# A change to a kernel

A Trainium2 kernel in raw Bass. Each change is traced through the code before it is run; then its result is given, and at the end why.

## The inputs

From the reference program:

~~~python
D_MODEL = 1024
BATCH = 1
SEQ = 512
DEPTH = 1
SB_HEADS = 8
SB_HEAD_DIM = 64
SB_WIDTH = SB_HEADS * SB_HEAD_DIM
SB_BLOCK = 128
GDN_HEADS = 4
GDN_HEAD_DIM = 128
GDN_WIDTH = GDN_HEADS * GDN_HEAD_DIM
GDN_CONV = 4
GDN_CHUNK = 64
D_MIX = SB_WIDTH + GDN_WIDTH
D_IN = 3 * SB_WIDTH + 4 * GDN_WIDTH + 2 * GDN_HEADS
PEER_HEADS = 8
PEER_NKEYS = 128
PEER_EXPERTS = PEER_NKEYS * PEER_NKEYS
PEER_DKEY = 256
PEER_HALF = PEER_DKEY // 2
PEER_TOPK = 16
PEER_TOKEN_BLOCK = 128
EPS = 1e-6
kernel_name = 'hybrid_stickbreak_gdn_peer'
_drawn_inputs = setup_inputs
def setup_inputs(seed: int = 0) -> dict:
    key = jax.random.key(seed)
    ks = jax.random.split(key, 17)
    f32 = jnp.float32
    L = DEPTH
    def nrm(k, shape, scale):
        return jax.random.normal(k, shape, f32) * scale
    def gain(k, shape):
        return 1.0 + 0.02 * jax.random.normal(k, shape, f32)
    dt = jnp.exp(jax.random.uniform(ks[8], (L, GDN_HEADS), f32, math.log(1e-3), math.log(1e-1)))
    return {
        'x': jax.random.normal(ks[0], (BATCH, SEQ, D_MODEL), f32),
        'norm1_g': gain(ks[1], (L, D_MODEL)),
        'w_in': nrm(ks[2], (L, D_MODEL, D_IN), D_MODEL ** -0.5),
        'sb_q_norm_g': gain(ks[3], (L, SB_HEAD_DIM)),
        'sb_k_norm_g': gain(ks[4], (L, SB_HEAD_DIM)),
        'sb_out_norm_g': gain(ks[5], (L, SB_HEAD_DIM)),
        'gdn_conv_w': nrm(ks[6], (L, GDN_CONV, 3 * GDN_WIDTH), GDN_CONV ** -0.5),
        'gdn_a_log': jnp.log(jax.random.uniform(ks[7], (L, GDN_HEADS), f32, 1.0, 16.0)),
        'gdn_dt_bias': dt + jnp.log(-jnp.expm1(-dt)),
        'gdn_out_norm_g': gain(ks[9], (L, GDN_HEAD_DIM)),
        'w_out': nrm(ks[10], (L, D_MIX, D_MODEL), D_MIX ** -0.5),
        'norm2_g': gain(ks[11], (L, D_MODEL)),
        'peer_w_q': nrm(ks[12], (L, D_MODEL, PEER_HEADS * PEER_DKEY), D_MODEL ** -0.5),
        'peer_keys1': nrm(ks[13], (L, PEER_HEADS, PEER_NKEYS, PEER_HALF), PEER_HALF ** -0.5),
        'peer_keys2': nrm(ks[14], (L, PEER_HEADS, PEER_NKEYS, PEER_HALF), PEER_HALF ** -0.5),
        'peer_u': nrm(ks[15], (L, PEER_EXPERTS, D_MODEL), D_MODEL ** -0.5),
        'peer_v': nrm(ks[16], (L, PEER_EXPERTS, D_MODEL), PEER_TOPK ** -0.5),
    }
def setup_inputs(seed=0):
    import zlib
    import numpy as np
    out = dict(_drawn_inputs(seed))
    spreads = {}
    factors = {'sb_q_norm_g': 5.552,
     'sb_k_norm_g': 6.448,
     'sb_out_norm_g': 3.399,
     'gdn_out_norm_g': 15.256,
     'norm2_g': 13.034}
    for name, (base, spread) in spreads.items():
        noise = np.random.default_rng([zlib.crc32(name.encode()), seed]).standard_normal(out[name].shape)
        drawn = base * np.exp(spread * noise) if base else spread * noise
        out[name] = __import__('jax').numpy.asarray(drawn.astype(out[name].dtype))
    for name, factor in factors.items():
        out[name] = (out[name] * factor).astype(out[name].dtype)
    return out
~~~

## The kernel

This version passes the check below. Parts that the changes do not touch are left out, as marked.

~~~python
import math
from contextlib import ExitStack
import concourse.bass as bass
from concourse import mybir
ALU = mybir.AluOpType
ACT = mybir.ActivationFunctionType
AX = mybir.AxisListType
F32 = mybir.dt.float32
I32 = mybir.dt.int32
U32 = mybir.dt.uint32
P = 128
D = 1024
T = 512
NT = T // P
DC = D // P
SBH, SBD = 8, 64
SBW = SBH * SBD
GH, GD = 4, 128
GW = GH * GD
CONV = 4
EPS = 1e-6
COL_GQ, COL_Z = 3 * SBW, 3 * SBW + 3 * GW
COL_AB = COL_Z + GW
PH, NKEYS, HALF, TOPK = 8, 128, 128, 16
KEY_BITS = 7
NS = 2 * PH
SEL = PH * TOPK
NEG = -1.0e30
LOWEST = -3.0e38
NL = 7
KB = 256
GT = 2
NG = NT // GT
TG = GT * P
BLOCK_COL = {"gq": COL_GQ, "gk": COL_GQ + GW, "gv": COL_GQ + 2 * GW, "z": COL_Z,
             "sq": 0, "sk": SBW, "sv": 2 * SBW}
CHANNELS = ("gq", "gk", "gv")
BY_TOKENS = ("z", "sk", "sq", "sv")
DHALF = DC // 2
BLOCKS = [["gk", "gq", "gv", "z", "sk", "sq", "sv"], ["sk", "sq", "sv", "gk", "gq", "gv", "z"]]
WCOLS = 256
NBLK = 2 * len(BLOCKS[0])
NUNIT = 2 * NBLK
WRING = [3, 2]
AT_ONCE = [4, 2, 1, 1]
def step_heads(t, i):
    n = AT_ONCE[t]
    return [i % 2 + 2 * (hh + n * (i // 2)) for hh in range(n)]
UH = 2
UK = UH * TOPK
NQ = P // UK
LAG = UK + 4
UNITS = NT * PH // UH
ZG, ZW = 36, 32
CHOOSE_AT, CHOOSE_EVERY = SEL - 20, 14
LINKS = 13
def link_places():
    at = {}
    first = {(i, h): (i - 1) * SEL + CHOOSE_AT + CHOOSE_EVERY * h for i in range(1, NT) for h in range(PH)}
    first.update({(0, h): 24 + CHOOSE_EVERY * (h - 3) for h in range(3, PH)})
    first[0, 2] = 9
    for choice, n in first.items():
        for link in range(LINKS):
            at.setdefault(n + link, []).append(choice + (link,))
    for link in range(LINKS):
        at.setdefault(1 + link // 2, []).append((0, 1, link))
    return at
LINK_AT = link_places()
CHOICES = [(0, 0)] + sorted({choice[:2] for links in LINK_AT.values() for choice in links})
SOFT_BEFORE = 8
WEIGH_BEFORE, WEIGH_AFTER = [UK - 4, UK - 3, UK - 2], [1, 2, 3]
PAIRS = 9 * UK
QUAD = 4
QUADS = (NT * SEL - PAIRS) // QUAD
QUAD_ROWS = 9
SINGLE = NT * SEL - QUAD
LATE = NT * SEL - 8
HEAD_SOFT = 6
SOFT = {UK * (k + 1) - SOFT_BEFORE: k for k in range(PAIRS // UK)}
def consumed():
    count, out = 0, {}
    for n in range(NT * SEL + LAG):
        k, j = divmod(n - LAG, UK)
        if 0 <= k < PAIRS // UK and j % NQ == NQ - 1:
            for jj in range(j - NQ + 1, j + 1):
                count += 1
                out["v", k * UK + jj] = count
        q = (n - QUAD_ROWS - PAIRS) // QUAD
        if (n - QUAD_ROWS) % QUAD == 0 and 0 <= q < QUADS:
            for j in range(QUAD):
                count += 1
                out["pair", PAIRS + QUAD * q + j] = count
    return out
CONSUMED = consumed()
PAIR_KB = [130 + 8 * a for a in range(9)] + [48 + 8 * a for a in range(4)] + [16 + 8 * a for a in range(4)] + [203]
def pair_slots():
    free = {}
    for a in range(5):
        free[13 + a] = max(CONSUMED["v", n] for n in range(PAIRS) if n % 10 in (2 * a, 2 * a + 1))
    out, turns = {}, [0] * len(PAIR_KB)
    for n in range(PAIRS, NT * SEL):
        p = n - PAIRS
        slot = p if p < 13 else min(free, key=free.get)
        turns[slot] += 1
        out[n] = slot, turns[slot], free.get(slot, 0)
        free[slot] = CONSUMED["pair", n]
    return out
PAIR_AT = pair_slots()
def spread(main, extra):
    out, j = [], 0
    for i, m in enumerate(main):
        out.append(m)
        want = len(extra) * (i + 1) // len(main)
        out += extra[j:want]
        j = want
    return out
def unit(g, u):
    b, k = divmod(u, 2)
    return BLOCKS[g][b // 2], b % 2, k
def is_rest(g, u):
    name, part, _ = unit(g, u)
    return name in BY_TOKENS and part == 1
def unit_of(g, name, part, k):
    return 4 * BLOCKS[g].index(name) + 2 * part + k
def inverse(t):
    return [("bc", t, 0), ("kk", t, 0)] + [(kind, t, lv) for lv in range(NL) for kind in ("x", "y")]
def recur(t):
    return [("nw", t, 0), ("vn", t, 0), ("os", t, 0), ("st", t, 0), ("on", t, 0)]
def stick(tiles, ahead):
    steps = [(t, i) for t in tiles for i in range(SBH // AT_ONCE[t])]
    out = []
    for k in range(len(steps) + ahead + 1):
        for kind, behind in (("z", 0), ("r", ahead), ("o", ahead + 1), ("sp", 1)):
            if 0 <= k - behind < len(steps):
                out.append((kind,) + steps[k - behind])
    return out
STICKS = [step[1:] for tiles in ([0, 1], [2, 3]) for step in stick(tiles, 2) if step[0] == "z"]
def route(t):
    return [[("h2T", t, 0)], [("h2T", t, 1)], [("q", t, 0)], [("qt", t, 0), ("q", t, 1)], [("s", t, 0), ("qt", t, 1), ("q", t, 2)],
            [("s", t, 1), ("qt", t, 2), ("q", t, 3)], [("s", t, 2), ("qt", t, 3)], [("s", t, 3)]]
ROUTE = [0, 1, 4, 8, 12, 16, 20, 23]
def by_tokens(t, i):
    return t > 0 or i > 1
def first_group():
    after = {0: [("ga", 0, 0)], 1: [("silu", 0, 0), ("ga", 0, 1)], 4: [("silu", 0, 3), ("sqr", 0, 0)],
             5: [("ss", 0, 0), ("silu", 0, 4), ("ga", 0, 2)], 8: [("silu", 0, 7), ("sqr", 0, 1)],
             9: [("ss", 0, 1), ("silu", 0, 8)],
             10: [("silu", 0, 9), ("qk", 0, 0), ("qk", 1, 0)], 13: [("mv", 0, 0)], 14: [("mv", 1, 0), ("mk", 0, 0)],
             15: [("mk", 1, 0)], 18: [("sn", 0, 1)], 19: [("sn", 1, 1)], 20: [("sback", 0, 1)],
             21: [("sback", 1, 1)], 22: [("sn", 0, 0)], 23: [("sn", 1, 0)], 24: [("sback", 0, 0)], 25: [("sback", 1, 0)]}
# ... lines 151 to 171 left out
ON_AT = 2
HELD = {("st", 1, 0): 0, ("on", 1, 0): ON_AT, ("add", 1, 0): 9, ("add", 1, 1): 9, ("n2", 1, 0): 9}
LAST_QUERIES = {26: [("q", 0, 3)], 28: [("qt", 0, 3)], 29: [("s", 0, 3)], 33: [("q", 1, 2)], 34: [("qt", 1, 2)],
# ... lines 175 to 192 left out
SCALE_AT, BEGIN = 32, 40
DELTA = 143
LEVELS = DELTA + 8
RECUR = LEVELS + 4 * NL
MIXED = RECUR + 20
END = MIXED + 14
# ... lines 199 to 231 left out
    kind, t, i = step
# ... lines 233 to 237 left out
    if kind in ("kk", "x", "mk", "nw", "os") or kind == "mix" and t < GT:
        return [a]
    if kind in ("qk", "y", "mv", "vn", "st"):
# ... lines 241 to 247 left out
    if kind in ("q1", "s1"):
# ... lines 249 to 251 left out
    if kind in ("h2T", "q", "qt", "s"):
# ... lines 253 to 255 left out
    if kind in ("mix", "wo") or kind == "sback" and t >= GT:
        return [2 + turn % 2]
    if kind in ("ht", "rb", "proj", "ss", "sback") or kind == "ga" and i != 1:
        return [turn % 4 if t == 0 or kind == "sback" else 2 + turn % 2]
    return []
def layer_kernel(nc, x, norm1_g, w_in, w_ab, sb_q_norm_g, sb_k_norm_g, sb_out_norm_g, gdn_conv_w, gdn_a_log,
# ... lines 262 to 267 left out
    BEFORE, AT = first_group(), places()
    ORDER = BEFORE + [step for n in sorted(AT) for step in AT[n]]
# ... lines 270 to 278 left out
    BEFORE_USES = {b: max(n for step, (bb, n) in USE.items() if bb == b) for b in range(8)}
    UNITS_DONE = [step for step in ORDER if step[0] == "proj" and unit(step[1], step[2])[0] in CHANNELS]
    NORMED = [step for step in ORDER if step[0] == "sn"]
    HALVED = [step[1:] for step in ORDER if step[0] == "proj" and unit(*step[1:])[0] in BY_TOKENS and unit(*step[1:])[1:] == (0, 1)]
    with ExitStack() as ctx:
        def sb(name, shape, dt=F32):
            return ctx.enter_context(nc.sbuf_tensor(name, shape, dt))
        def sem(name):
            return ctx.enter_context(nc.semaphore(name))
        arena = sb("arena", [P, 211 * KB])
        def at(kb, *shape):
            n = math.prod(shape)
            o = int(kb * KB)
            v = arena[:, o:o + n]
            if len(shape) == 2:
                v = v.rearrange("p (a b) -> p a b", a=shape[0])
            elif len(shape) == 3:
                v = v.rearrange("p (a b c) -> p a b c", a=shape[0], b=shape[1])
            return v
        xs = at(0, NT, D)
        S = at(189, GH, P)
# ... lines 300 to 330 left out
        def of_tiles(i0, i1, i2, i3):
            return [at(k, GH, P) for k in (i0, i1, i2, i3)]
# ... lines 333 to 341 left out
        w_q_h = [[at(k + 4 * c, NS * HALF // 2) for c in range(DC)] for k in (16, 138)]
        w_q_s = [at(138 + 8 * c, NS * HALF) for c in range(DC)]
        keysT = at(130, NS, NKEYS)
        UB, VB = 8, 10
# ... lines 346 to 348 left out
        FIRST = 10
        first_row = [at(k, D) for k in (8, 12, 80, 84, 174, 122, 126, 170, 178, 182)]
        EARLY, EARLY_AT = 8, 29
        zrows = [at(80, UK * ZG), at(84.5, UK * ZG)]
        eid = [at(89 + 0.5 * i, SEL).bitcast(U32) for i in range(2)]
        gates = [at(90 + 0.5 * i, SEL) for i in range(2)]
        dots, gel, wt = (at(91 + 0.5 * i, SEL) for i in range(3))
# ... lines 356 to 359 left out
        best, esum, erec = (at(94.5 + i * 0.0625, TOPK) for i in (0, 3, 4))
# ... lines 361 to 368 left out
        diag_w = [at(106 + 2 * i, QUAD, P) for i in range(2)]
        quad_w = [at(94.8125 + 0.0625 * i, QUAD) for i in range(2)]
        qs = [at(110, NS, P), at(122, NS, P)]
        h2T = [at(k, DC, P) for k in (118, 182, 118, 118)]
        iota = sb("iota", [P, TOPK], U32)
        ident = sb("ident", [P, P])
# ... lines 375 to 391 left out
        psum = ctx.enter_context(nc.psum_tensor("psum", [P, 8, 512], F32))
# ... lines 393 to 404 left out
        s = {n: sem(n) for n in (
            "ident_rdy", "consts", "g1_in", "par_in", "wab_in", "wout_in", "wo_part", "wq_in", "keys_in", "g2_in",
            "halved", "xss_rdy", "eps_rdy", "x0_rdy", "root_rdy", "diag_rdy", "conv_done", "silu_done", "gsq_rdy", "rs_rdy", "gate_dve", "gate_act",
            "sq_rdy", "snorm", "qd_rdy", "decT_add", "dec_rdy", "s_rdy", "on_rdy", "osq_rdy", "osum_rdy", "oroot_rdy", "nsum_rdy", "nroot_rdy", "osn_rdy",
            "l_rdy", "sp_rdy", "r_ps",
            "h2_half", "h2p_rdy", "e_out", "u_free", "v_free",
            "eight", "linked", "weighed", "gel_rdy", "z_clear", "e_head", "recip", "gel4", "scaled", "spread", "last_spread", "y_half", "y_out", "late_added", "last_out", "stored")}
        def filled(kind, t, i=0, slot=0):
            b, n = USE[kind, t, i, slot]
            return bank_full[b], n
        def read(kind, t, i=0, slot=0):
            b, n = USE[kind, t, i, slot]
            return bank_read[b], n
        def bank_for(kind, t, i=0, slot=0):
            return bank[USE[kind, t, i, slot][0]]
        def heads(v):
            return v.rearrange("p (h i) -> p h i", h=GH)
        def half_of(v, lv, second):
            return v.rearrange("p (n two z) -> p n two z", two=2, z=1 << lv)[:, :, second]
        def halves_of(v, lv, second):
            return v.rearrange("p h (n two z) -> p (h n) two z", two=2, z=1 << lv)[:, :, second]
        def linked(t, h, link):
            return s["linked"], CHOICES.index((t, h)) * LINKS + link + 1
        def turned(g, dc):
            return read("ht", g, dc if g else dc // 2)
        def of(g):
            return slice(g * GT, (g + 1) * GT)
        def u_place(n):
            if n >= PAIRS:
                slot, turn_, _ = PAIR_AT[n]
                return pair_row[slot][:, 0:D], pair_in[slot], turn_
            if n < FIRST:
                return first_row[n], first_in[n], 1
            return u_row[(n - FIRST) % UB], u_in[(n - FIRST) % UB], (n - FIRST) // UB + 1
        def v_place(n):
            return v_row[n % VB], v_in[n % VB], n // VB + 1, CONSUMED["v", n - VB] if n >= VB else 0
        def unit_rows(j):
            group, place = j % NQ, j // NQ
            return group, place, group * (UK // NQ) + place
# ... lines 444 to 452 left out
        def _(sp):
            def w_block(g, b):
                block_ = BLOCK_COL[BLOCKS[g][b // 2]] // WCOLS + b % 2
                slot = b % WRING[g]
                if b >= WRING[g]:
                    last = 2 * (b - WRING[g]) + 1
                    if unit(g, last)[0] in BY_TOKENS and not is_rest(g, last):
                        sp.wait_ge(s["halved"], HALVED.index((g, last)) + 1)
                    else:
                        sp.wait_ge(*filled("proj", g, last))
                sp.dma_start(wbuf[g][slot], w_in[block_]).then_inc(w_block_in[g][slot], 16)
# ... lines 464 to 531 left out
            def tri(dst, src, op, base, cm, step, fill):
                return pool.affine_select(out=dst, in_=src, compare_op=op, fill=fill, base=base,
                                          pattern=[[step, P]], channel_multiplier=cm)
# ... lines 535 to 595 left out
            def gather_v(k, j):
                n = k * UK + j
                at_ = unit_rows(j)[2]
                if j == 0:
                    pool.wait_ge(*linked(k * UH // PH, k * UH % PH + UH - 1, 12))
                row, landed, _, free = v_place(n)
                if free > 0:
                    pool.wait_ge(s["v_free"], free)
                pool.indirect_dma_start(row, None, v_d,
                                        bass.IndirectOffsetOnAxis(ap=eidT[k % (2 * PH // UH)][:, at_:at_ + 1], axis=0)
                                        ).then_inc(landed, 16)
# ... lines 607 to 644 left out
        def _(pe):
            def claim(kind, t, i=0, slot=0):
                b, n = USE[kind, t, i, slot]
                if n > 1:
                    pe.wait_ge(bank_read[b], n - 1)
                return bank[b]
# ... lines 651 to 830 left out
            def step_(kind, t, i):
# ... lines 832 to 904 left out
                elif kind == "h2T":
                    ps = claim("h2T", t, i)
                    pe.wait_ge(s["h2_half"], 2 * t + i + 1)
                    for c in range(4):
                        mm = pe.transpose(ps[:, c * P:(c + 1) * P], h2[t][:, (4 * i + c) * P:(4 * i + c + 1) * P], ident[:])
                    mm.then_inc(filled("h2T", t, i)[0], 1)
                elif kind == "q":
                    ps = claim("q", t, i)
                    if i == 0:
                        for a in range(2):
                            pe.wait_ge(*read("h2T", t, a))
                    if i % 2 == 0:
                        pe.wait_ge(s["wq_in"], 16 * DC * (3 if t >= GT else 1 + i // 2))
# ... lines 918 to 928 left out
                elif kind == "q1":
                    ps = claim("q1", 0, i)
                    if i == 0:
                        for a in range(2):
                            pe.wait_ge(*read("h2T", 0, a))
                        pe.wait_ge(s["wq_in"], 16 * DC)
                    for j in range(2 * i, 2 * i + 2):
                        for c in range(DC):
                            mm = pe.matmul(ps[:, j * P:(j + 1) * P], w_q_h[0][c][:, j * HALF:(j + 1) * HALF], h2T[0][:, c],
                                           start=c == 0, stop=c == DC - 1)
                    mm.then_inc(filled("q1", 0, i)[0], 1)
                elif kind == "s1":
                    ps = claim("s1", 0, i)
                    pe.wait_ge(*read("q1", 0, i))
                    pe.wait_ge(s["keys_in"], 16)
                    for j in range(2 * i, 2 * i + 2):
                        mm = pe.matmul(ps[:, j * NKEYS:(j + 1) * NKEYS], qs[0][:, j], keysT[:, j], start=True, stop=True)
                    mm.then_inc(filled("s1", 0, i)[0], 1)
                elif kind == "qt":
                    ps = claim("qt", t, i)
                    pe.wait_ge(*read("q", t, i))
                    for j in range(4):
                        mm = pe.transpose(ps[:, j * P:(j + 1) * P], qs[t % 2][:, 4 * i + j], ident[:])
# ... lines 952 to 961 left out
            def load_y(i):
                if 0 < i < NT - 1:
                    pe.wait_ge(s["y_out"], 2 * i)
                else:
                    for b in y_bank[i]:
                        pe.wait_ge(bank_read[b], BEFORE_USES[b])
                for half in range(2):
                    pe.wait_ge(*read("wo", i, half))
                    pe.matmul(bank[y_bank[i][half]], ident[:] if i == NT - 1 else swap, xs[:, i, half * 512:(half + 1) * 512], start=True,
                              stop=False, skip_group_check=True)
            def rows(k, j):
                if j == 0:
                    pe.wait_ge(s["weighed"], 6 * (k + 1))
                last = k % (SEL // UK) == SEL // UK - 1 and j + NQ == UK
                for half, jj in [(half, jj) for half in range(2) for jj in range(j, j + NQ)]:
# ... lines 977 to 985 left out
                                   start=False, stop=last, skip_group_check=True)
                    if half:
                        mm.then_inc(s["v_free"], 1)
                    elif last and jj == j + NQ - 1:
                        mm.then_inc(s["y_half"], 1)
            def quad_rows(q):
                if q < QUADS - 1:
                    pe.wait_ge(s["spread"], q + 1)
                for j in range(QUAD):
                    n = PAIRS + QUAD * q + j
                    if q == QUADS - 1:
                        pe.wait_ge(s["last_spread"], j + 1)
                    i, c = divmod(n, SEL)
                    if n >= SINGLE:
                        pe.wait_ge(last_in[n - SINGLE], 16)
                    row = pair_row[PAIR_AT[n][0]]
                    for half in range(2 if n < LATE else 1):
                        mm = pe.matmul(bank[y_bank[i][half]], diag_w[q % 2][:, j], row[:, D + half * 512:D + (half + 1) * 512],
                                       start=False, stop=c == SEL - 1 or half == 1 and n == LATE - 1, skip_group_check=True)
                        if half == 0 and c == SEL - 1 and n < LATE:
                            mm.then_inc(s["y_half"], 1)
                    mm.then_inc(s["v_free"], 1)
            pe.wait_ge(s["ident_rdy"], 1)
            for step in BEFORE:
                step_(*step)
            for n in range(NT * SEL + LAG):
# ... lines 1012 to 1025 left out
        def _(act):
            def gate_steps(g, i):
                tiles = of(g)
                if i == 1:
                    act.wait_ge(s["par_in"], 16 * len(pars))
                    act.preload_act_table_set("natural_log_exp_and_others")
                    if g == 0:
# ... lines 1033 to 1065 left out
            def silu(g, u):
                name, part, k = unit(g, u)
                n = UNITS_DONE.index(("proj", g, u))
                act.wait_ge(s["conv_done"], n + 1)
                dst = {"gk": gkT, "gq": gqT, "gv": gvT}[name][g][:, 2 * part + k]
                act.activation(dst, conv[g][n % 2], ACT.Silu).then_inc(s["silu_done"], 1)
# ... lines 1072 to 1098 left out
            def step_(kind, t, i):
# ... lines 1100 to 1154 left out
                elif kind == "bc":
                    act.wait_ge(*filled("bc", t))
                    if t == 3:
                        for i in range(SBH // AT_ONCE[3]):
                            act.wait_ge(*filled("o", 3, i))
                    act.activation(qdT[t], heads(bank_for("bc", t)), ACT.Exp).then_inc(s["qd_rdy"], 1)
                    act.wait_ge(*read("bc", t))
                    for h in range(GH):
# ... lines 1163 to 1178 left out
                elif kind in ("nw", "vn"):
                    act.wait_ge(*filled(kind, t))
                    act.copy((nwT if kind == "nw" else nv)[t], heads(bank_for(kind, t))).then_inc(read(kind, t)[0], 1)
                elif kind == "os":
                    act.wait_ge(*filled("os", t))
                    if t == 3:
                        act.wait_ge(s["on_rdy"], 3)
                    act.activation(og_sq[t], bank_for("os", t), ACT.Square)
                    act.copy(og[g][:, t % GT], bank_for("os", t)).then_inc(read("os", t)[0], 1)
                elif kind == "osn":
                    act.drain()
                    act.activation(osb_sq[t], osb[g] if t >= GT else osb[g][:, t], ACT.Square).then_inc(s["osq_rdy"], 1)
                    if t < GT:
                        act.wait_ge(s["osum_rdy"], t + 1)
                        act.activation(oroot, st[:, 1, 0:GH + SBH], ACT.Ln)
                        act.drain()
                        act.activation(oroot, oroot, ACT.Exp, scale=-0.5).then_inc(s["oroot_rdy"], 1)
                elif kind == "n2" and t < GT:
                    act.wait_ge(s["nsum_rdy"], t + 1)
                    act.activation(nroot, st[:, 1, 0:1], ACT.Ln)
                    act.drain()
                    act.activation(nroot, nroot, ACT.Exp, scale=-0.5).then_inc(s["nroot_rdy"], 1)
                elif kind == "mix":
                    act.wait_ge(*filled("mix", t, i))
# ... lines 1203 to 1207 left out
                elif kind == "h2T":
                    act.wait_ge(*filled("h2T", t, i))
                    if t == 1 and i == 0:
                        act.wait_ge(s["u_free"], FIRST)
                    elif t and i == 0:
                        act.wait_ge(*filled("q", t - 1, 3))
                    act.copy(h2T[t][:, 4 * i:4 * i + 4], heads(bank_for("h2T", t, i))).then_inc(read("h2T", t, i)[0], 1)
                elif kind == "q":
                    act.wait_ge(*filled("q", t, i))
                    if t >= 2:
                        act.wait_ge(*linked(t - 2, PH - 1, 3))
                    elif t == 1 and i == 0:
                        act.wait_ge(s["u_free"], 7)
                    act.copy(qs[t % 2][:, 4 * i:4 * i + 4], heads(bank_for("q", t, i))).then_inc(read("q", t, i)[0], 1)
                elif kind in ("q1", "s1"):
                    act.wait_ge(*filled(kind, 0, i))
                    two = slice(2 * i, 2 * i + 2)
                    act.copy(qs[0][:, two], heads(bank_for(kind, 0, i))[:, two]).then_inc(read(kind, 0, i)[0], 1)
                    if kind == "s1" and i == 0:
                        load_h2(0)
                elif kind == "qt":
                    act.wait_ge(*filled("qt", t, i))
                    act.copy(qs[t % 2][:, 4 * i:4 * i + 4], heads(bank_for("qt", t, i))).then_inc(read("qt", t, i)[0], 1)
                elif kind == "s":
                    act.wait_ge(*filled("s", t, i))
                    act.copy(qs[t % 2][:, 4 * i:4 * i + 4], heads(bank_for("s", t, i))).then_inc(read("s", t, i)[0], 1)
            def soft(k):
                v = gates[k * UK // SEL % 2][:, k * UK % SEL:k * UK % SEL + UK]
                act.wait_ge(*linked(k * UH // PH, k * UH % PH + UH - 1, 7))
                act.activation(v, v, ACT.Exp).then_inc(s["e_out"], 1)
            def finish(i):
                for half in range(2):
                    if half:
                        act.wait_ge(s["v_free"], SEL * (i + 1))
                    else:
                        act.wait_ge(s["y_half"], i + 1)
                    act.copy(xs[:, i, half * 512:(half + 1) * 512], bank[y_bank[i][half]]).then_inc(s["y_out"], 1)
            def load_h2(i):
                act.wait_ge(s["h2_half"], 2 * i + 2)
                if 0 < i < NT - 1:
                    act.wait_ge(s["u_free"], i * SEL)
                else:
                    for b in (4, 5) if i == 0 else (0, 1):
                        act.wait_ge(bank_read[b], BEFORE_USES[b])
                for half in range(2):
                    ins = act.copy(h2p[i][:, half * 512:(half + 1) * 512], h2[i][:, half * 512:(half + 1) * 512])
                ins.then_inc(s["h2p_rdy"], 1)
            def gelu(k):
                c = slice(k % (SEL // UK) * UK, (k % (SEL // UK) + 1) * UK)
                act.wait_ge(s["u_free"], (k + 1) * UK)
                act.activation(gel[:, c], dots[:, c], ACT.Gelu).then_inc(s["gel_rdy"], 1)
            def soft_head(hp):
                i, c = divmod(PAIRS + TOPK * hp, SEL)
                v = gates[i % 2][:, c:c + TOPK]
                act.preload_act_table_set("natural_log_exp_and_others")
                act.wait_ge(*linked(i, c // TOPK, 7))
                act.activation(v, v, ACT.Exp, accum_out=esum[:, 4 + hp % 4:5 + hp % 4]).then_inc(s["e_head"], 1)
                act.preload_act_table_set("gelu_and_others")
            def gelu_quad(q):
                n = PAIRS + QUAD * q
                c = n % SEL
                act.wait_ge(s["u_free"], n + QUAD)
                act.activation(gel[:, c:c + QUAD], dots[:, c:c + QUAD], ACT.Gelu).then_inc(s["gel4"], 1)
            def spread_quad(q):
                act.wait_ge(s["scaled"], q + 1)
                if q >= 2:
                    act.wait_ge(s["v_free"], CONSUMED["pair", PAIRS + QUAD * (q - 1) - 1])
                which = ident[:] if PAIRS + QUAD * q >= (NT - 1) * SEL else swap
                for j in range(QUAD):
                    ins = act.activation(diag_w[q % 2][:, j], which, ACT.Copy, scale=quad_w[q % 2][:, j:j + 1])
                    if q == QUADS - 1:
                        ins.then_inc(s["last_spread"], 1)
                if q < QUADS - 1:
                    ins.then_inc(s["spread"], 1)
            for step in BEFORE:
                step_(*step)
            for n in range(NT * SEL + 1):
                i, c = divmod(n, SEL)
                if i and c == 0 and i < NT - 1:
                    load_h2(i)
                if n and n % UK == 0 and n <= PAIRS:
                    gelu(n // UK - 1)
                    if n < PAIRS:
                        act.preload_act_table_set("natural_log_exp_and_others")
                if n > PAIRS and (n - PAIRS) % QUAD == 0:
                    gelu_quad((n - PAIRS) // QUAD - 1)
                if n > PAIRS + QUAD and (n - PAIRS) % QUAD == 2:
                    spread_quad((n - PAIRS) // QUAD - 1)
                if n == PAIRS + 10:
                    load_h2(NT - 1)
                if i in (1, 2) and c == LAG:
                    finish(i - 1)
                if n == (NT - 1) * SEL + QUAD_ROWS + 2:
                    finish(NT - 2)
                if (n + HEAD_SOFT) % TOPK == 0 and PAIRS <= n + HEAD_SOFT < NT * SEL:
                    soft_head((n + HEAD_SOFT - PAIRS) // TOPK)
                if n in SOFT:
                    soft(SOFT[n])
                for step in AT.get(n, []):
                    step_(*step)
            spread_quad(QUADS - 1)
            act.wait_ge(s["v_free"], NT * SEL)
            act.copy(xs[:, NT - 1, 0:512], bank[y_bank[NT - 1][0]]).then_inc(s["y_out"], 1)
            act.wait_ge(s["last_out"], 1)
            act.dma_start(out_d[:, NT - 1, 512:1024], xs[:, NT - 1, 512:1024]).then_inc(s["stored"], 16)
        @block.vector
        def _(dve):
# ... lines 1315 to 1330 left out
            def newton(dst, root, w):
                t = st[:, 2, 0:dst.shape[-1]]
                dve.scalar_tensor_tensor(t, root, -0.5, w, ALU.mult, ALU.mult)
                dve.drain()
                dve.tensor_tensor(t, t, root, ALU.mult)
                dve.drain()
                dve.scalar_tensor_tensor(dst, t, 1.5, root, ALU.add, ALU.mult)
                dve.drain()
# ... lines 1339 to 1359 left out
            def conv_unit(g, u):
# ... lines 1361 to 1363 left out
                if n == 0:
                    dve.wait_ge(s["consts"], 1)
                    dve.wait_ge(s["par_in"], 16 * len(pars))
                r, c, w = raw[g][n % 2], conv[g][n % 2], cwc[:, ch]
                dve.wait_ge(*read("proj", g, u))
# ... lines 1369 to 1588 left out
            def step_(kind, t, i):
                g = t // GT
                if kind == "xsc":
                    scale_x(t)
                elif kind == "ht" and t == 0:
                    if i == 0:
                        dve.wait_ge(s["g1_in"], 16)
                        dve.wait_ge(*filled("rb", 0))
                        dve.tensor_copy(conv[0][1], bank_for("rb", 0)[:, 0:TG]).then_inc(read("rb", 0)[0], 1)
                        dve.drain()
                    dve.wait_ge(*filled("ht", 0, i))
                    for c in range(2):
                        ins = dve.scalar_tensor_tensor(hT[0][:, 2 * i + c], bank_for("ht", 0, i)[:, c * TG:(c + 1) * TG], g1c[:, 2 * i + c:2 * i + c + 1],
                                                       conv[0][1], ALU.mult, ALU.mult)
                    ins.then_inc(read("ht", 0, i)[0], 1)
                elif kind == "proj" and unit(t, i)[0] in CHANNELS:
                    conv_unit(t, i)
                elif kind == "ga":
                    gate_steps(t, i)
                elif kind == "ss":
                    lengths(t, i)
                elif kind == "sn":
                    dve.wait_ge(s["sq_rdy"], NORMED.index(("sn", t, i)) + 1)
                    v, sq = stage["sk" if i else "sq"][g], squares[g]
                    if g == 0:
                        v, sq = v[:, t], sq[:, t]
                    norm_heads(v, sq, 1.0 if i else SBD ** -0.5).then_inc(s["snorm"], 1)
                elif kind == "sp":
                    attention(t, i)
                elif kind == "osn" and t >= GT:
                    dve.wait_ge(s["osq_rdy"], t + 1)
                    norm_heads(osb[g] if t >= GT else osb[g][:, t], osb_sq[t], 1.0).then_inc(s["osn_rdy"], 1)
                elif kind == "add":
                    dve.wait_ge(*filled("wo", t, i))
                    xv = xs[:, t, i * 512:(i + 1) * 512]
                    dve.tensor_tensor(xv, xv, bank_for("wo", t, i), ALU.add).then_inc(read("wo", t, i)[0], 1)
                    if t < GT:
                        square_half(t, i)
                elif kind == "n2":
                    norm2(t)
                elif kind == "choose":
                    choose_first(i)
                elif kind in ("bc", "kk", "qk", "x", "y", "st", "on"):
                    delta(kind, t, i)
# ... lines 1633 to 1719 left out
            def choose_rest(scores, pair_, pair_rest, first):
# ... lines 1721 to 1751 left out
                dve.scalar_tensor_tensor(eid[0][:, last], ids[:, 0:8], float(NKEYS), ids[:, 8:16], ALU.mult, ALU.add
                                         ).then_inc(s["linked"], LINKS)
            def weigh(k, link):
                c = slice(k * UK % SEL, k * UK % SEL + UK)
                v = gates[k * UK // SEL % 2][:, c].rearrange("p (h k) -> p h k", h=UH)
                if link == 0:
                    dve.wait_ge(s["e_out"], k + 1)
                else:
                    dve.wait_ge(s["weighed"], 6 * k + link)
                if link == 0:
                    ins = dve.tensor_reduce(esum[:, 0:UH], v, AX.X, ALU.add)
                elif link == 1:
                    ins = dve.reciprocal(erec[:, 0:UH], esum[:, 0:UH])
                elif link == 2:
                    ins = dve.tensor_tensor(v, v, erec[:, 0:UH].unsqueeze(2).to_broadcast([P, UH, TOPK]), ALU.mult)
                elif link == 3:
                    dve.wait_ge(s["gel_rdy"], k + 1)
                    ins = dve.tensor_tensor(wt[:, c].rearrange("p (h k) -> p h k", h=UH), gel[:, c].rearrange("p (h k) -> p h k", h=UH), v,
                                            ALU.mult)
                elif link == 4:
                    ins = dve.transpose(wT, wt[:, c])
                else:
                    if k >= 2:
                        dve.wait_ge(s["v_free"], (k - 1) * UK)
                    else:
                        dve.wait_ge(s["z_clear"], 1)
                    ins = dve.tensor_tensor(zrows[k % 2].rearrange("p (g x) -> p g x", x=ZG)[:, :, 0:NQ].rearrange("p (a b) x -> p a b x", a=NQ),
                                            wT.rearrange("p (a b) -> p a b", a=NQ).unsqueeze(3).to_broadcast([P, NQ, UK // NQ, NQ]),
                                            quarter.unsqueeze(1).unsqueeze(1).to_broadcast([P, NQ, UK // NQ, NQ]), ALU.mult)
                ins.then_inc(s["weighed"], 1)
            def weigh_head(hp):
                dve.wait_ge(s["e_head"], hp + 1)
                dve.reciprocal(erec[:, 4 + hp % 4:5 + hp % 4], esum[:, 4 + hp % 4:5 + hp % 4]).then_inc(s["recip"], 1)
            def scale_quad(q):
                n = PAIRS + QUAD * q
                i, c = divmod(n, SEL)
                hp = (n - PAIRS) // TOPK
                dve.wait_ge(s["gel4"], q + 1)
                dve.wait_ge(s["recip"], hp + 1)
                if q >= 2:
                    dve.wait_ge(s["spread"], q - 1)
                dve.scalar_tensor_tensor(quad_w[q % 2], gel[:, c:c + QUAD], erec[:, 4 + hp % 4:5 + hp % 4], gates[i % 2][:, c:c + QUAD],
                                         ALU.mult, ALU.mult).then_inc(s["scaled"], 1)
            def add_late(n):
                q, j = divmod(n - PAIRS, QUAD)
                row, w = pair_row[PAIR_AT[n][0]][:, D + 512:2 * D], quad_w[q % 2][:, j:j + 1]
                dve.wait_ge(s["scaled"], q + 1)
                if n >= SINGLE:
                    dve.wait_ge(last_in[n - SINGLE], 16)
                if n == LATE:
                    ins = dve.tensor_scalar(late_sum, row, w, None, ALU.mult)
                else:
                    dve.wait_ge(s["late_added"], n - LATE)
                    ins = dve.scalar_tensor_tensor(late_sum, row, w, late_sum, ALU.mult, ALU.add)
                ins.then_inc(s["late_added"], 1)
            dve.memset(S, 0.0).then_inc(s["s_rdy"], 1)
            for step in BEFORE:
                if step not in HELD:
                    step_(*step)
            dve.wait_ge(s["h2p_rdy"], 1)
            for n in range(NT * SEL):
                i, c = divmod(n, SEL)
                if i and c == 0:
                    dve.wait_ge(s["h2p_rdy"], i + 1)
                row, landed, times = u_place(n)
                dve.wait_ge(landed, 16 * times)
                dve.tensor_tensor_reduce(row, row, h2p[i], 1.0, 0.0, ALU.mult, ALU.add, dots[:, c:c + 1]).then_inc(s["u_free"], 1)
                for step in HELD:
                    if HELD[step] == n:
                        step_(*step)
                for step in AT.get(n, []):
                    step_(*step)
                for link in LINK_AT.get(n, []):
                    choose(*link)
                if UK <= n < PAIRS + UK and c % UK in WEIGH_AFTER:
                    weigh(n // UK - 1, WEIGH_AFTER.index(c % UK) + 3)
                if n < PAIRS and c % UK in WEIGH_BEFORE:
                    weigh(n // UK, WEIGH_BEFORE.index(c % UK))
                if n >= PAIRS and c % TOPK == 0:
                    weigh_head((n - PAIRS) // TOPK)
                if n > PAIRS + QUAD and (n - PAIRS) % QUAD == (0 if n >= SINGLE else 1):
                    scale_quad((n - PAIRS) // QUAD - 1)
            for n in range(LATE, SINGLE):
                add_late(n)
                if n == LATE:
                    scale_quad(QUADS - 1)
            for n in range(SINGLE, NT * SEL):
                add_late(n)
            dve.wait_ge(s["v_free"], CONSUMED["pair", LATE - 1])
            dve.wait_ge(s["late_added"], NT * SEL - LATE)
            dve.tensor_tensor(xs[:, NT - 1, 512:1024], bank[y_bank[NT - 1][1]], late_sum, ALU.add).then_inc(s["last_out"], 1)
_OUTS = ((1, T, D), "float32")
def kernel(**inputs):
    import numpy as _np
    import concourse.bacc as _bacc
    from concourse import mybir as _mybir
    from concourse.bass_utils import run_bass_kernel_spmd as _run
    a = {k: _np.asarray(v) for k, v in inputs.items()}
    w = a["w_in"][0].reshape(DC, P, -1).transpose(1, 0, 2)
    blocks = w[:, :, :COL_AB].reshape(P, DC, COL_AB // WCOLS, WCOLS).transpose(2, 0, 1, 3).copy()
    for name in BY_TOKENS:
        c = BLOCK_COL[name]
        for half in range(2):
            blocks[c // WCOLS + half] = w[:, half * DHALF:(half + 1) * DHALF, c:c + 2 * WCOLS].reshape(P, DC, WCOLS)
    a["w_in"] = blocks
    a["w_ab"] = w[:, :, COL_AB:]
    a["norm1_g"] = a["norm1_g"][0].reshape(DC, P).T
    a["gdn_conv_w"] = a["gdn_conv_w"][0].reshape(CONV, 3 * GH, P).transpose(2, 1, 0)
    keys = _np.stack([a.pop("peer_keys1")[0], a.pop("peer_keys2")[0]], 1)
    a["peer_uv"] = _np.concatenate([a["peer_u"][0], a["peer_v"][0]], 1)
    a["keys_t"] = keys.reshape(1, NS, NKEYS, HALF).transpose(0, 1, 3, 2)
    nc = _bacc.Bacc("TRN2", target_bir_lowering=False, num_devices=1, dynamic_dma_scratch_size=8192)
    arrays, args = {}, []
    for name in ("x", "norm1_g", "w_in", "w_ab", "sb_q_norm_g", "sb_k_norm_g", "sb_out_norm_g", "gdn_conv_w", "gdn_a_log",
                 "gdn_dt_bias", "gdn_out_norm_g", "w_out", "norm2_g", "peer_w_q", "keys_t", "peer_u", "peer_v", "peer_uv"):
        v = _np.ascontiguousarray(a[name])
        arrays[f"in_{name}"] = v
        args.append(nc.dram_tensor(f"in_{name}", v.shape, _mybir.dt.from_np(v.dtype), kind="ExternalInput").ap())
    out = nc.dram_tensor("out_0", _OUTS[0], _mybir.dt.from_np(_np.dtype(_OUTS[1])), kind="ExternalOutput").ap()
    layer_kernel(nc, *args, out)
    r = _run(nc, [arrays], core_ids=[0])
    return r.results[0]["out_0"]
~~~

## The check

Each version is built for the chip and then run in the instruction-level simulator with its race detector on. The run must end, and the outputs must be finite and agree with the reference within bounds. A version can fail by a data race, a semaphore race, a deadlock, NaN or inf, wrong values, a read of memory that it has not written, or a refusal by the build. The simulator fills memory that was never written with NaN and refuses most reads of bytes that still belong to an earlier tile.

## Change 1, to the kernel above

~~~diff
--- before.py
+++ after.py
@@ -74,7 +74,8 @@
 QUADS = (NT * SEL - PAIRS) // QUAD
 QUAD_ROWS = 9
 SINGLE = NT * SEL - QUAD
-LATE = NT * SEL - 8
+ALONE = NT * SEL - 2 * QUAD
+LATE = [ALONE, ALONE + 1] + list(range(SINGLE, NT * SEL))
 HEAD_SOFT = 6
 SOFT = {UK * (k + 1) - SOFT_BEFORE: k for k in range(PAIRS // UK)}
 def consumed():
@@ -408,7 +409,7 @@
             "sq_rdy", "snorm", "qd_rdy", "decT_add", "dec_rdy", "s_rdy", "on_rdy", "osq_rdy", "osum_rdy", "oroot_rdy", "nsum_rdy", "nroot_rdy", "osn_rdy",
             "l_rdy", "sp_rdy", "r_ps",
             "h2_half", "h2p_rdy", "e_out", "u_free", "v_free",
-            "eight", "linked", "weighed", "gel_rdy", "z_clear", "e_head", "recip", "gel4", "scaled", "spread", "last_spread", "y_half", "y_out", "late_added", "last_out", "stored")}
+            "eight", "linked", "weighed", "gel_rdy", "z_clear", "e_head", "recip", "gel4", "scaled", "spread", "gel1", "row_scaled", "row_spread", "y_half", "y_out", "late_added", "last_out", "stored")}
         def filled(kind, t, i=0, slot=0):
             b, n = USE[kind, t, i, slot]
             return bank_full[b], n
@@ -934,7 +935,7 @@
                         pe.wait_ge(s["wq_in"], 16 * DC)
                     for j in range(2 * i, 2 * i + 2):
                         for c in range(DC):
-                            mm = pe.matmul(ps[:, j * P:(j + 1) * P], w_q_h[0][c][:, j * HALF:(j + 1) * HALF], h2T[0][:, c],
+                            mm = pe.matmul(ps[:, j % 4 * P:(j % 4 + 1) * P], w_q_h[0][c][:, j * HALF:(j + 1) * HALF], h2T[0][:, c],
                                            start=c == 0, stop=c == DC - 1)
                     mm.then_inc(filled("q1", 0, i)[0], 1)
                 elif kind == "s1":
@@ -942,7 +943,7 @@
                     pe.wait_ge(*read("q1", 0, i))
                     pe.wait_ge(s["keys_in"], 16)
                     for j in range(2 * i, 2 * i + 2):
-                        mm = pe.matmul(ps[:, j * NKEYS:(j + 1) * NKEYS], qs[0][:, j], keysT[:, j], start=True, stop=True)
+                        mm = pe.matmul(ps[:, j % 4 * NKEYS:(j % 4 + 1) * NKEYS], qs[0][:, j], keysT[:, j], start=True, stop=True)
                     mm.then_inc(filled("s1", 0, i)[0], 1)
                 elif kind == "qt":
                     ps = claim("qt", t, i)
@@ -989,20 +990,20 @@
                     elif last and jj == j + NQ - 1:
                         mm.then_inc(s["y_half"], 1)
             def quad_rows(q):
-                if q < QUADS - 1:
+                if q < QUADS - 2:
                     pe.wait_ge(s["spread"], q + 1)
                 for j in range(QUAD):
                     n = PAIRS + QUAD * q + j
-                    if q == QUADS - 1:
-                        pe.wait_ge(s["last_spread"], j + 1)
+                    if n >= ALONE:
+                        pe.wait_ge(s["row_spread"], n - ALONE + 1)
                     i, c = divmod(n, SEL)
                     if n >= SINGLE:
                         pe.wait_ge(last_in[n - SINGLE], 16)
                     row = pair_row[PAIR_AT[n][0]]
-                    for half in range(2 if n < LATE else 1):
+                    for half in range(1 if n in LATE else 2):
                         mm = pe.matmul(bank[y_bank[i][half]], diag_w[q % 2][:, j], row[:, D + half * 512:D + (half + 1) * 512],
-                                       start=False, stop=c == SEL - 1 or half == 1 and n == LATE - 1, skip_group_check=True)
-                        if half == 0 and c == SEL - 1 and n < LATE:
+                                       start=False, stop=c == SEL - 1 or half == 1 and n == SINGLE - 1, skip_group_check=True)
+                        if half == 0 and c == SEL - 1 and n < ALONE:
                             mm.then_inc(s["y_half"], 1)
                     mm.then_inc(s["v_free"], 1)
             pe.wait_ge(s["ident_rdy"], 1)
@@ -1221,8 +1222,8 @@
                     act.copy(qs[t % 2][:, 4 * i:4 * i + 4], heads(bank_for("q", t, i))).then_inc(read("q", t, i)[0], 1)
                 elif kind in ("q1", "s1"):
                     act.wait_ge(*filled(kind, 0, i))
-                    two = slice(2 * i, 2 * i + 2)
-                    act.copy(qs[0][:, two], heads(bank_for(kind, 0, i))[:, two]).then_inc(read(kind, 0, i)[0], 1)
+                    two = slice(2 * i % 4, 2 * i % 4 + 2)
+                    act.copy(qs[0][:, 2 * i:2 * i + 2], heads(bank_for(kind, 0, i))[:, two]).then_inc(read(kind, 0, i)[0], 1)
                     if kind == "s1" and i == 0:
                         load_h2(0)
                 elif kind == "qt":
@@ -1275,10 +1276,16 @@
                 which = ident[:] if PAIRS + QUAD * q >= (NT - 1) * SEL else swap
                 for j in range(QUAD):
                     ins = act.activation(diag_w[q % 2][:, j], which, ACT.Copy, scale=quad_w[q % 2][:, j:j + 1])
-                    if q == QUADS - 1:
-                        ins.then_inc(s["last_spread"], 1)
-                if q < QUADS - 1:
-                    ins.then_inc(s["spread"], 1)
+                ins.then_inc(s["spread"], 1)
+            def row_alone(n):
+                q, j = divmod(n - PAIRS, QUAD)
+                c = n % SEL
+                act.wait_ge(s["u_free"], n + 1)
+                act.activation(gel[:, c:c + 1], dots[:, c:c + 1], ACT.Gelu).then_inc(s["gel1"], 1)
+                if j == 0:
+                    act.wait_ge(s["v_free"], CONSUMED["pair", PAIRS + QUAD * (q - 1) - 1])
+                act.wait_ge(s["row_scaled"], n - ALONE + 1)
+                act.activation(diag_w[q % 2][:, j], ident[:], ACT.Copy, scale=quad_w[q % 2][:, j:j + 1]).then_inc(s["row_spread"], 1)
             for step in BEFORE:
                 step_(*step)
             for n in range(NT * SEL + 1):
@@ -1289,10 +1296,14 @@
                     gelu(n // UK - 1)
                     if n < PAIRS:
                         act.preload_act_table_set("natural_log_exp_and_others")
-                if n > PAIRS and (n - PAIRS) % QUAD == 0:
+                if PAIRS < n <= ALONE and (n - PAIRS) % QUAD == 0:
                     gelu_quad((n - PAIRS) // QUAD - 1)
-                if n > PAIRS + QUAD and (n - PAIRS) % QUAD == 2:
+                if PAIRS + QUAD < n < ALONE and (n - PAIRS) % QUAD == 2:
                     spread_quad((n - PAIRS) // QUAD - 1)
+                if n == ALONE:
+                    spread_quad(QUADS - 3)
+                if n > ALONE:
+                    row_alone(n - 1)
                 if n == PAIRS + 10:
                     load_h2(NT - 1)
                 if i in (1, 2) and c == LAG:
@@ -1305,7 +1316,6 @@
                     soft(SOFT[n])
                 for step in AT.get(n, []):
                     step_(*step)
-            spread_quad(QUADS - 1)
             act.wait_ge(s["v_free"], NT * SEL)
             act.copy(xs[:, NT - 1, 0:512], bank[y_bank[NT - 1][0]]).then_inc(s["y_out"], 1)
             act.wait_ge(s["last_out"], 1)
@@ -1792,16 +1802,25 @@
                     dve.wait_ge(s["spread"], q - 1)
                 dve.scalar_tensor_tensor(quad_w[q % 2], gel[:, c:c + QUAD], erec[:, 4 + hp % 4:5 + hp % 4], gates[i % 2][:, c:c + QUAD],
                                          ALU.mult, ALU.mult).then_inc(s["scaled"], 1)
+            def scale_row(n):
+                q, j = divmod(n - PAIRS, QUAD)
+                c = n % SEL
+                dve.wait_ge(s["gel1"], n - ALONE + 1)
+                if j == 0:
+                    dve.wait_ge(s["spread"], q - 1)
+                hp = (n - PAIRS) // TOPK
+                dve.scalar_tensor_tensor(quad_w[q % 2][:, j:j + 1], gel[:, c:c + 1], erec[:, 4 + hp % 4:5 + hp % 4], gates[1][:, c:c + 1],
+                                         ALU.mult, ALU.mult).then_inc(s["row_scaled"], 1)
             def add_late(n):
                 q, j = divmod(n - PAIRS, QUAD)
                 row, w = pair_row[PAIR_AT[n][0]][:, D + 512:2 * D], quad_w[q % 2][:, j:j + 1]
-                dve.wait_ge(s["scaled"], q + 1)
+                dve.wait_ge(s["row_scaled"], n - ALONE + 1)
                 if n >= SINGLE:
                     dve.wait_ge(last_in[n - SINGLE], 16)
-                if n == LATE:
+                if n == LATE[0]:
                     ins = dve.tensor_scalar(late_sum, row, w, None, ALU.mult)
                 else:
-                    dve.wait_ge(s["late_added"], n - LATE)
+                    dve.wait_ge(s["late_added"], LATE.index(n))
                     ins = dve.scalar_tensor_tensor(late_sum, row, w, late_sum, ALU.mult, ALU.add)
                 ins.then_inc(s["late_added"], 1)
             dve.memset(S, 0.0).then_inc(s["s_rdy"], 1)
@@ -1814,6 +1833,12 @@
                 if i and c == 0:
                     dve.wait_ge(s["h2p_rdy"], i + 1)
                 row, landed, times = u_place(n)
+                if n == ALONE:
+                    scale_quad(QUADS - 3)
+                elif ALONE < n < SINGLE:
+                    scale_row(n - 1)
+                    if n > ALONE + 1:
+                        add_late(n - 2)
                 dve.wait_ge(landed, 16 * times)
                 dve.tensor_tensor_reduce(row, row, h2p[i], 1.0, 0.0, ALU.mult, ALU.add, dots[:, c:c + 1]).then_inc(s["u_free"], 1)
                 for step in HELD:
@@ -1829,16 +1854,15 @@
                     weigh(n // UK, WEIGH_BEFORE.index(c % UK))
                 if n >= PAIRS and c % TOPK == 0:
                     weigh_head((n - PAIRS) // TOPK)
-                if n > PAIRS + QUAD and (n - PAIRS) % QUAD == (0 if n >= SINGLE else 1):
+                if PAIRS + QUAD < n < ALONE and (n - PAIRS) % QUAD == 0:
                     scale_quad((n - PAIRS) // QUAD - 1)
-            for n in range(LATE, SINGLE):
+                if n >= SINGLE:
+                    scale_row(n - 1)
+            scale_row(NT * SEL - 1)
+            for n in LATE[2:]:
                 add_late(n)
-                if n == LATE:
-                    scale_quad(QUADS - 1)
-            for n in range(SINGLE, NT * SEL):
-                add_late(n)
-            dve.wait_ge(s["v_free"], CONSUMED["pair", LATE - 1])
-            dve.wait_ge(s["late_added"], NT * SEL - LATE)
+            dve.wait_ge(s["v_free"], CONSUMED["pair", SINGLE - 1])
+            dve.wait_ge(s["late_added"], len(LATE))
             dve.tensor_tensor(xs[:, NT - 1, 512:1024], bank[y_bank[NT - 1][1]], late_sum, ALU.add).then_inc(s["last_out"], 1)
 _OUTS = ((1, T, D), "float32")
 def kernel(**inputs):
~~~

### Trace

1. The diff in order.
 - Constants: `LATE` turns from the integer 504 into a list; `ALONE` is new.
 - Semaphores: `last_spread` goes; `gel1`, `row_scaled`, `row_spread` come.
 - `q1`/`s1` on PE and ACT: PSUM columns indexed with `j % 4`, and `two` with `2 * i % 4`.
 - `quad_rows`: rows from `ALONE` on wait on `row_spread`; half choice and `stop` use the new `LATE`.
 - `spread_quad`: always increments `spread` once. `row_alone` is new on ACT (`gel`, `diag_w`).
 - ACT loop: `gelu_quad` and `spread_quad` are bounded by `ALONE`; `spread_quad(QUADS - 3)` comes at `ALONE`; the trailing call goes.
 - DVE: `scale_row` is new (`quad_w`); `add_late` waits on `row_scaled`; the `scale_quad` condition changes from remainder 1 (or 0 late) to remainder 0.
 - DVE tail: new order and new final waits.

2. Constants. `UK` = 2·16 = 32, `PAIRS` = 9·32 = 288, `NT * SEL` = 512, `QUADS` = 224/4 = 56. `SINGLE` = 508 and `ALONE` = 504. `LATE` = [504, 505, 508, 509, 510, 511]. Rows 504 to 511 belong to quads 54 and 55, so quads 0 to 53 stay on the grouped path. The printed uses of `LATE` are all updated to list use. Any use in left-out lines (`gather_pair`, for instance) cannot be read here.

3. Does the `q1`/`s1` change move data? A bank holds 512 fp32, which is four blocks of 128. For i = 0, j is 0, 1; for i = 1, j is 2, 3. `j % 4` equals j, and `2 * i % 4` parses as `(2 * i) % 4`, giving 0 and 2. The ACT destination `2 * i:2 * i + 2` is what `two` was. For i of 2 or more, PE and ACT use the same residue, and the destination is the true head. Both sides agree.

4. The row path, first trips. In the ACT loop `n > ALONE` calls `row_alone(n - 1)` for n = 505 to 512, that is rows 504 to 511, since the range ends at 512. Each waits `u_free` >= n + 1, raises `gel1`, then waits `row_scaled`. DVE calls `scale_row(504)` at n = 505, 505 at 506, 506 at 507; the later `n >= SINGLE` clause calls 507 at 508 up to 510 at 511; the tail calls 511. That is eight rows in order, matching `n - ALONE + 1`.

5. Does `scale_row` overwrite `quad_w` too early? Row 504 has q = 54, j = 0 and waits `spread` >= 53, the end of quad 52, the last user of `quad_w[0]`. Row 508 has q = 55 and waits `spread` >= 54, quad 53. Those targets need 54 `spread` increments, for quads 0 to 53. The dropped `recip` wait: rows 504 to 511 have hp = 216//16 = 13, and `scale_quad(53)` (n = 500, hp 13) already waits `recip` >= 14 on the same engine. `erec` is therefore finished before these reads.

6. `diag_w` reuse: `row_alone(504)` waits `v_free` at `CONSUMED["pair", 499]`, the last row of quad 52; row 508 waits for row 503. Both are the previous users of that half. Rows 1 to 3 of each quad follow on the same ACT queue. `gates[1]` is right for rows of tile 3, since 3 % 2 = 1.

7. PE tail: `half in range(1 if n in LATE else 2)` gives 506 and 507 both halves, and 507 carries `stop` for half 1. DVE's final read waits for `CONSUMED["pair", 507]` and for `late_added` >= 6. `add_late` runs for 504 (at n = 506), 505 (at 507), then 508 to 511, with `LATE.index` giving 0 to 5. That chain counts properly.

8. Now the grouped quads on DVE. New condition: `if PAIRS + QUAD < n < ALONE and (n - PAIRS) % QUAD == 0: scale_quad((n - PAIRS) // QUAD - 1)`. The old one took remainder 1 with `n > PAIRS + QUAD`, so its first hit was n = 293, giving 5//4 - 1 = 0, quad 0. Which quad does the new one hit first? At n = 292 the test is 292 < 292, false. The next n with remainder 0 is 296, giving 8//4 - 1 = 1. Is quad 0 called from elsewhere? The only other printed call is `scale_quad(QUADS - 3)` at n = 504, quad 53. So quad 0 is never scaled.

9. Count of `scaled`: n = 296, 300, ..., 500 gives quads 1 to 52, plus quad 53 at 504, which is 53 increments. `spread_quad(53)` needs `scaled` >= 54, which cannot be met. Is there an earlier stop? ACT runs `gelu_quad(0)` at n = 292, so `gel4` = 1. At n = 294 remainder 2 with 292 < 294 < 504 calls `spread_quad(0)`, whose first line is `act.wait_ge(s["scaled"], q + 1)`, that is `scaled` >= 1.

10. Who makes `scaled` reach 1? Its first increment is now from DVE's `scale_quad(1)` at n = 296. That begins `dve.wait_ge(s["gel4"], q + 1)`, that is `gel4` >= 2. The second `gel4` increment is `gelu_quad(1)`, issued by ACT at n = 296, behind the `spread_quad(0)` wait in ACT's own program. ACT waits for DVE and DVE waits for ACT.

11. Can another increment break the cycle? `scaled` is incremented only at the end of `scale_quad`, and `gel4` only in `gelu_quad`; `scale_row` uses `row_scaled` and `row_alone` uses `gel1`. The Trainium skill's DMA and semaphore rules play no part here, since both counts come from compute instructions. Its overview page says engines run their own streams and meet only through semaphores, so a wait ahead of `gelu_quad(1)` in ACT's stream holds it back. ACT does not reach n = 296, and DVE does not pass it.

12. Does anything visible go wrong earlier? Up to row 291 the changed lines alter only the `q1`/`s1` indices, which closed in step 3. `quad_w[0]` unwritten would matter only if `spread_quad(0)` ran, and it never gets past its wait. PE then stalls in `quad_rows(0)` on `spread` >= 1.

13. Weighing. The row path, the PE halves and the late sum count correctly by themselves. Moving `scale_quad` to remainder 0 while keeping the strict bound `PAIRS + QUAD < n` drops quad 0, and `scaled` >= 1 and `gel4` >= 2 then wait on each other on every schedule. The forecast is a deadlock around row 296.

Verdict before the run: it deadlocks (chance of passing: 2 in 100).

### Result

The version deadlocked.

~~~text
DeadlockException: Deadlock detected!
simulate(): machine quiescent with 49 timeline(s) still parked — deadlock:
  core 0 I-11491: parked on SemWait { wait: SyncWait { sync_type: semaphore, id: 225, ant_name: Some("gel4"), wait_mode: sem_ge_imm, wait_value: Some(2), wait_reg: None }, receive_overhead_ns: 11 }
  core 0 I-204: parked on SemWait { wait: SyncWait { sync_type: semaphore, id: 232, ant_name: Some("y_out"), wait_mode: sem_ge_imm, wait_value: Some(5), wait_reg: None }, receive_overhead_ns: 0 }
  core 0 I-2555: parked on SemWait { wait: SyncWait { sync_type: semaphore, id: 217, ant_name: Some("v_free"), wait_mode: sem_ge_imm, wait_value: Some(261), wait_reg: None }, receive_overhead_ns: 8 }
  core 0 I-6615: parked on SemWait { wait: SyncWait { sync_type: semaphore, id: 227, ant_name: Some("spread"), wait_mode: sem_ge_imm, wait_value: Some(1), wait_reg: None }, receive_overhead_ns: 29 }
[cut]
~~~

## Trying a fix

Steps 8 to 11 found this fault. The message's `gel4` >= 2 is the wait of `scale_quad(1)`, and `spread` >= 1 is PE's in `quad_rows(0)`; the ACT wait on `scaled` is not shown, the message being cut. Quad 0 must be scaled first; remainder 1 restores n = 293.

~~~diff
--- before.py
+++ after.py
@@ -1855,5 +1855,5 @@
                 if n >= PAIRS and c % TOPK == 0:
                     weigh_head((n - PAIRS) // TOPK)
-                if PAIRS + QUAD < n < ALONE and (n - PAIRS) % QUAD == 0:
+                if PAIRS + QUAD < n < ALONE and (n - PAIRS) % QUAD == 1:
                     scale_quad((n - PAIRS) // QUAD - 1)
                 if n >= SINGLE:
~~~

Rows 293, 297 to 501 now scale quads 0 to 52, and row 504 scales quad 53, so `scaled` reaches 54 in order and each wait for `gel4` is met by an earlier ACT row. The grouped schedule is the one that passed before. The remaining risk is the tail, which has not yet run: `late_sum` is now written from row 506 on, and its placement is in left-out lines. A pass is likely. Chance of passing: 88 in 100.

The patched version passed the check.

The run confirms that the patch cures the fault and that the tail, not run on a chip, completes in the simulator. It gives up the change's one-row-earlier scaling; lowering the bound to admit n = 292 is another place to mend. "The grouped schedule is the one that passed before" fails for quad 53, scaled at 505 before and at 504 now. "met by an earlier ACT row" fails there too: `gelu_quad(53)` is at 504. The `late_sum` risk rested on left-out lines.

## Why change 1 failed

The deciding rule comes from the code: a wait needs an increment that does not sit behind it. The Trainium skill's overview page gives each engine its own stream, joined only by semaphores, so a chip would hang as well (not run). Before the change, the bound `n > PAIRS + QUAD` was paired with remainder 1, and that pairing kept the first quad in the sequence.

The trace in hindsight. The forecast was right. Steps 8 to 10 decided it. Step 1 is wrong on one point that does not touch the fault: in `quad_rows` only the choice of halves uses the new `LATE`, while `stop` compares with `SINGLE - 1`, as step 7 has it. Step 2 left uses of `LATE` in unprinted lines open; the pass of the patched version shows none that stops it. That pass likewise supports, in the simulator, the row path of steps 4 to 7, which the patch leaves as the change wrote it.

To carry over. When the remainder in a periodic trigger is changed, recompute the first n that satisfies both the bound and the remainder, and check that it still yields item 0 and that the number of calls matches what the waiting engine counts.
